# A change to a kernel

A Trainium2 kernel in raw Bass. Each change is traced through the code before it is run; then its result is given, and at the end why.

## The inputs

From the reference program:

~~~python
D_MODEL = 1024
BATCH = 1
SEQ = 256
DEPTH = 1
N_MEM = 256
MEM_HEADS = 4
MEM_HEAD_DIM = 128
MEM_WIDTH = MEM_HEADS * MEM_HEAD_DIM
GDN_HEADS = 4
GDN_HEAD_DIM = 128
GDN_WIDTH = GDN_HEADS * GDN_HEAD_DIM
GDN_CONV = 4
GDN_CHUNK = 64
CONV_WIDTH = 512
SHORT_CONV = 3
N_BRANCH = 3
N_EXPERTS = 32
TOP_K = 4
D_FF_EXPERT = 1024
SWIGLU_LIMIT = 7.0
SWIGLU_ALPHA = 1.702
MOE_BLOCK = 256
LN_EPS = 1e-5
RMS_EPS = 1e-6
DEEPNORM_ALPHA = (2 * DEPTH) ** 0.25
DEEPNORM_BETA = (8 * DEPTH) ** -0.25
IN_SPLIT_SIZES = (3 * GDN_WIDTH, GDN_HEADS, GDN_HEADS, GDN_WIDTH,
                  CONV_WIDTH, CONV_WIDTH, CONV_WIDTH, MEM_WIDTH, N_BRANCH * D_MODEL)
D_IN_PROJ = 3 * GDN_WIDTH + 2 * GDN_HEADS + GDN_WIDTH + 3 * CONV_WIDTH + MEM_WIDTH + N_BRANCH * D_MODEL
kernel_name = 'hybrid_gdn_shortconv_memxattn_moe_deepnorm'
_drawn_inputs = setup_inputs
def setup_inputs(seed: int = 0) -> dict:
    key = jax.random.key(seed)
    ks = jax.random.split(key, 24)
    f32 = jnp.float32
    L = DEPTH
    def nrm(k, shape, scale):
        return jax.random.normal(k, shape, f32) * scale
    dt = jnp.exp(jax.random.uniform(ks[7], (L, GDN_HEADS), f32, float(np.log(1e-3)), float(np.log(1e-1))))
    return {
        'x': nrm(ks[0], (BATCH, SEQ, D_MODEL), 1.0),
        'mem': nrm(ks[1], (BATCH, N_MEM, D_MODEL), 1.0),
        'ln0_g': 1.0 + nrm(ks[2], (D_MODEL,), 0.02),
        'ln0_b': nrm(ks[3], (D_MODEL,), 0.02),
        'w_in': nrm(ks[4], (L, D_MODEL, D_IN_PROJ), D_MODEL ** -0.5),
        'conv_qkv': nrm(ks[5], (L, GDN_CONV, 3 * GDN_WIDTH), GDN_CONV ** -0.5),
        'conv_mix': nrm(ks[6], (L, SHORT_CONV, CONV_WIDTH), SHORT_CONV ** -0.5),
        'a_log': jnp.log(jax.random.uniform(ks[8], (L, GDN_HEADS), f32, 1.0, 16.0)),
        'dt_bias': dt + jnp.log(-jnp.expm1(-dt)),
        'gdn_norm': 1.0 + nrm(ks[9], (L, GDN_HEAD_DIM), 0.02),
        'w_mem_kv': nrm(ks[10], (L, D_MODEL, 2 * MEM_WIDTH), D_MODEL ** -0.5),
        'w_br': nrm(ks[11], (L, N_BRANCH, GDN_WIDTH, D_MODEL), GDN_WIDTH ** -0.5),
        'w_o': nrm(ks[12], (L, D_MODEL, D_MODEL), DEEPNORM_BETA * D_MODEL ** -0.5),
        'ln1_g': 1.0 + nrm(ks[13], (L, D_MODEL), 0.02),
        'ln1_b': nrm(ks[14], (L, D_MODEL), 0.02),
        'w_router': nrm(ks[15], (L, D_MODEL, N_EXPERTS), D_MODEL ** -0.5),
        'b_router': nrm(ks[16], (L, N_EXPERTS), 0.01),
        'w_gate_up': nrm(ks[17], (L, N_EXPERTS, D_MODEL, 2 * D_FF_EXPERT), D_MODEL ** -0.5),
        'b_gate_up': nrm(ks[18], (L, N_EXPERTS, 2 * D_FF_EXPERT), 0.01),
        'w_down': nrm(ks[19], (L, N_EXPERTS, D_FF_EXPERT, D_MODEL), DEEPNORM_BETA * D_FF_EXPERT ** -0.5),
        'b_down': nrm(ks[20], (L, N_EXPERTS, D_MODEL), 0.01),
        'ln2_g': 1.0 + nrm(ks[21], (L, D_MODEL), 0.02),
        'ln2_b': nrm(ks[22], (L, D_MODEL), 0.02),
    }
def setup_inputs(seed=0):
    import zlib
    import numpy as np
    out = dict(_drawn_inputs(seed))
    spreads = {}
    factors = {'gdn_norm': 4.293,
     'b_router': 2.933,
     'b_gate_up': 8.0,
     'b_down': 8.0,
     'ln2_g': 2.751,
     'ln2_b': 2.828}
    for name, (base, spread) in spreads.items():
        noise = np.random.default_rng([zlib.crc32(name.encode()), seed]).standard_normal(out[name].shape)
        drawn = base * np.exp(spread * noise) if base else spread * noise
        out[name] = __import__('jax').numpy.asarray(drawn.astype(out[name].dtype))
    for name, factor in factors.items():
        out[name] = (out[name] * factor).astype(out[name].dtype)
    return out
~~~

## The kernel

This version passes the check below. Parts that the changes do not touch are left out, as marked.

~~~python
from contextlib import ExitStack
import concourse.bass as bass
from concourse import mybir
F32 = mybir.dt.float32
F32R = mybir.dt.float32r
I32 = mybir.dt.int32
U32 = mybir.dt.uint32
BF16 = mybir.dt.bfloat16
ALU = mybir.AluOpType
ACT = mybir.ActivationFunctionType
AX = mybir.AxisListType
P = 128
D = 1024
T = 256
NT = T // P
KD = D // P
H = 4
DH = 128
W = H * DH
NMEM = 256
CHUNK = 64
NPB = NT * H
LEVELS = 6
NE = 32
TOPK = 4
FF = 1024
CAP = 64
EXTRA = T * TOPK // CAP
ITEMS = NE + EXTRA + 1
SLOT = 4096
RAW = 3
PIECE = SLOT // 4
SPLITS = 3
EC = 6
RING = 10
ROUND = 5
ROUNDS = (NE - 2) // ROUND
assert ROUND * EC % RING == 0 and ROUNDS * ROUND == NE - 2
LN_EPS = 1e-5
RMS_EPS = 1e-6
ALPHA = 2 ** 0.25
LIMIT = 7.0
SWIGLU_ALPHA = 1.702
NOT_HERE = 1000.0
BIG = 1e30
C_QKV, C_AB = 0, 3 * W
C_Z = C_AB + 2 * H
C_XC, C_GB, C_GC, C_QM = C_Z + W, C_Z + 2 * W, C_Z + 3 * W, C_Z + 4 * W
C_GL = C_Z + 5 * W
MIXER_SLOTS = (
# ... lines 51 to 55 left out
)
N_MIX = len(MIXER_SLOTS)
GDN_STEPS = (
    ["scalars", "decay", "norms", "scores", "tokens"]
    + [f"{half}{n}" for n in range(LEVELS) for half in ("lx", "xlx")]
    + ["kcum"]
    + [f"{half}{n}" for n in range(T // CHUNK) for half in ("vnew", "state")]
    + ["onorm"]
)
def mixer_schedule():
    order = [("memT", n) for n in range(4)]
    order += [("km", 0), ("ln", 0, 0), ("km", 1), ("ln", 0, 1), ("km", 2), ("km", 3)]
    order += [("hT", t, j) for t in range(NT) for j in range(2)] + [("ab", 0)]
    order += [("vm", n) for n in range(NT)]
    order += [("qkv", n) for n in range(5)] + [("g", "scalars")]
    order += [("qkv", n) for n in range(5, 9)] + [("g", "decay")]
    order += [("qkv", n) for n in range(9, 12)]
    attention = [("score", 0), ("score", 1), ("score", 2), ("score", 3), ("pT", 0), ("pT", 1), ("ym", 0),
                 ("pT", 2), ("ym", 1), ("pT", 3), ("ym", 2), ("ym", 3)]
    long = [(kind, n) for kind in ("z", "xc", "gc", "gb", "qm") for n in range(4)]
    g = [s for s in GDN_STEPS if s not in ("scalars", "decay")]
    for unit in long:
        order += [unit, ("g", g.pop(0))]
    for n in range(KD):
        order += [("gate", 2, n)] + ([("g", g.pop(0))] if g else [])
        order += attention[:2] if n < 6 else []
        attention = attention[2:]
    assert not g and not attention
    for b in (2, 1, 0):
        order += [("gate", b, n) for n in range(KD)] if b < 2 else []
        for n in range(KD):
            order += [("br", b, n)] + ([("sum", n)] if b == 0 else [])
        order += [("ya", 0)] if b == 2 else []
    for n in range(2):
        order += [("wo", n, t) for t in range(NT)]
    for t in range(NT):
        order += [("ln", 1, t)] + [("x1T", t, j) for j in range(2)] + [("logits", t)]
    order += [("rank", 0)]
    out, q = [("prep", n) for n in range(SPLITS)], 0
    uses = {}
# ... lines 96 to 109 left out
SCHEDULE, PIECES_OF = mixer_schedule()
NOT_UNITS = ("g", "prep", "ln", "ya", "sum")
UNITS = [s for s in SCHEDULE if s[0] not in NOT_UNITS]
BANKS = 3
def hybrid_layer(nc, x, mem, ln0_g, ln0_b, w_in, conv_qkv, conv_mix, a_log, dt_bias, gdn_norm,
                 w_mem_kv, w_br, w_o, ln1_g, ln1_b, w_router, b_router, w_gate_up, b_gate_up,
                 w_down, b_down, ln2_g, ln2_b, out):
    with ExitStack() as ctx:
        def sb(name, shape, dt=F32, scope=ctx):
            return scope.enter_context(nc.sbuf_tensor(name, shape, dt))
        def sem(name):
            return ctx.enter_context(nc.semaphore(name))
        ps = [ctx.enter_context(nc.psum_tensor(f"bank{n}", [P, 512], F32)) for n in range(8)]
        class Space:
            def __init__(self, tensor, size):
                self.tensor, self.size, self.used = tensor, size, 0
            def at(self, start, *shape):
                n = 1
                for k in shape:
                    n *= k
                assert start + n <= self.size, (start + n, self.size)
                a = self.tensor[:, start:start + n]
                if len(shape) == 2:
                    a = a.rearrange("p (a b) -> p a b", b=shape[1])
                return a
            def new(self, *shape):
                a, n = self.at(self.used, *shape), 1
                for k in shape:
                    n *= k
                self.used += n
                return a
# ... lines 141 to 144 left out
        ident = sb("ident", [P, P])
        ones = sb("ones", [P, P])
        block_upper = sb("block_upper", [P, P])
        block_ones = sb("block_ones", [P, P])
        negmask = sb("negmask", [P, P])
        before = sb("before", [P, P])
# ... lines 151 to 157 left out
        top_i = sb("top_i", [P, NT, 8], U32)
        ids_i = sb("ids_i", [1, ITEMS], I32)
        count_i = sb("count_i", [1, 1], I32)
        tiny = Space(sb("tiny", [P, 188]), 188)
        ln_stats = [[tiny.new(6) for _ in range(2)] for _ in range(NT)]
        ln_mv, ln_std, ln_rstd = tiny.new(NT, 2), tiny.new(NT), tiny.new(NT)
        eps_ln, eps_rms = tiny.new(1), tiny.new(1)
        pre_g, beta = tiny.new(NT, H), tiny.new(NT, H)
        t_a, t_b, t_c = tiny.new(NT, H), tiny.new(NT, H), tiny.new(NT, H)
        g_log, ea = tiny.new(NT, H), tiny.new(H)
        gcum, bexp, kend_s = tiny.new(NT, H), tiny.new(NT, H), tiny.new(NT, H)
        chunk_decay = tiny.new(NPB, 2)
        s_max, s_neg, s_sum, s_rec = (tiny.new(H, NT) for _ in range(4))
        o_ss, o_rs = tiny.new(NPB), tiny.new(NPB)
        early = ExitStack()
        EARLY = 22000
        e = Space(sb("early", [P, EARLY], scope=early), EARLY)
        R = 1024
        o_pad = e.used; qkv_pad = e.new(12, T + 3)
        squares = e.at(o_pad, 2 * H, T)
# ... lines 178 to 181 left out
        qT, kT, vT = qkvT[:, 0:H, :], qkvT[:, H:2 * H, :], qkvT[:, 2 * H:3 * H, :]
# ... lines 183 to 187 left out
        LT = e.new(NPB, P)
        kend = e.new(NPB, P)
        o_gb = e.used + H * T
        zs, gb, xc, qm = (e.new(H, T) for _ in range(4))
# ... lines 192 to 194 left out
        pT = e.at(upad_o, H, T)
        DEAD = e.used
        o_x = e.used; X, XT = e.new(NPB, P), e.new(NPB, P)
        lnp0 = e.at(o_x, 2, D)
        merged = e.at(o_x, KD, T)
        o_mem = e.used; mem_tok = e.new(NT, D)
        g_rows, beta_rows = e.at(o_mem, NPB, P), e.at(o_mem + R, NPB, P)
        probs = e.at(o_mem, H, 2 * T).rearrange("p h (t m) -> p h t m", t=NT)
        gates = e.at(o_mem, KD, T)
        GATED = e.used
        act_hi, act_lo = (sb(n, [P, KD, T], F32R, early) for n in ("act_hi", "act_lo"))
# ... lines 206 to 208 left out
        LATE = 36700
# ... lines 210 to 221 left out
        logits, el, mask = l.new(NT, NE), l.new(NT, NE), l.new(NT, NE)
# ... lines 223 to 234 left out
        x1T = l.at(l.used - KD * T, KD, T)
        RING_SLOTS = [raw[:, n, :] for n in range(RAW)] + first_slots + late_slots
# ... lines 237 to 249 left out
        split_lo = {"dve": sem("split_lo_dve"), "pool": sem("split_lo_pool")}
# ... lines 251 to 257 left out
        ln_var, ln_root, ln_done = sem("ln_var"), sem("ln_root"), sem("ln_done")
        conv_done, silu_done = sem("conv_done"), sem("silu_done")
        g_pe, g_dve, g_act, g_pool = sem("g_pe"), sem("g_dve"), sem("g_act"), sem("g_pool")
        ab_split, ab_act, ab_dve = sem("ab_split"), sem("ab_act"), sem("ab_dve")
        g_dve_scal, g_dve_sq = sem("g_dve_scal"), sem("g_dve_sq")
# ... lines 263 to 266 left out
        sum_ready, sum_hi, sum_split = sem("sum_ready"), sem("sum_hi"), sem("sum_split")
# ... lines 268 to 279 left out
        def bank_of(u):
            return unit_at[u] % BANKS
        def turn_of(u):
            return unit_at[u] // BANKS + 1
# ... lines 284 to 289 left out
                else:
                    v = u[:-1] + (1,) if u[0] in ("vm", "wo") else u
                    piece_end[q] = (bank_full[bank_of(v)], turn_of(v))
        def lo_engine(q):
            return "pool" if q % 2 == 0 else "dve"
        def piece_views(q):
            n, j = q // 4, q % 4
            kind = MIXER_SLOTS[n][0]
            flat, hi, lo = raw[:, n % RAW, :], w_hi[:, q % SPLITS, :], w_lo[:, q % SPLITS, :]
            if kind == "br":
                k, src = H, flat.rearrange("p (k n) -> p k n", k=H)[:, :, 2 * P * j:2 * P * (j + 1)]
            elif MIXER_SLOTS[n] == ("kv", W) or kind == "wo":
                k, src = 2, flat.rearrange("p (k n) -> p k n", k=KD)[:, 2 * j:2 * j + 2, :]
            else:
                k, src = KD, flat.rearrange("p (k n) -> p k n", k=KD)[:, :, P * j:P * (j + 1)]
            return src, hi.rearrange("p (k n) -> p k n", k=k), lo.rearrange("p (k n) -> p k n", k=k)
        def as_f32(a):
            return a.bitcast(F32)
        GP, GD, GA = {}, {}, {}
        gp = gd = ga = 0
        for name in GDN_STEPS:
            gp += 1
            GP[name] = gp
            ga += {"decay": 3, "norms": 1, "tokens": 1, "kcum": 1, "onorm": 1}.get(name, 1 if name.startswith("lx") else 0)
            GA[name] = ga
            gd += {"scalars": 1, "decay": 1, "norms": 1, "scores": 1, "tokens": 1, "onorm": 2}.get(
                name, 1 if name.startswith(("xlx", "vnew", "state")) else 0)
            GD[name] = gd
        def act_gdn(act, name):
            a = nc.scalar
            if name == "decay":
                act.wait_ge(g_dve, GD["decay"])
                for n in range(2):
                    a.activation(expg[:, H * n:H * n + H, :].rearrange("p a b -> p (a b)"), ps[4 + n][:, :], ACT.Exp)
                a.activation(bexp, gcum, ACT.Exp).then_inc(g_act, 1)
                a.activation(kend_s, kend_s, ACT.Exp).then_inc(g_act, 1)
                a.activation(decayT, decayT, ACT.Exp).then_inc(g_act, 1)
            elif name == "norms":
                act.wait_ge(g_pe, GP["norms"])
                for n in range(4):
                    ins = a.activation(squares[:, 2 * n:2 * n + 2, :].rearrange("p a b -> p (a b)"), ps[4 + n][:, :],
                                       ACT.Sqrt, bias=eps_rms[:, 0:1])
                ins.then_inc(g_act, 1)
            elif name == "tokens":
                act.wait_ge(g_pe, GP["tokens"])
                act.wait_ge(g_act, GA["decay"])
                for p in range(NPB):
                    ins = a.activation(kend[:, p, :], ps[4 + p // 4][:, (p % 4) * P:(p % 4 + 1) * P], ACT.Copy,
                                       scale=kend_s[:, p // H, p % H:p % H + 1])
                ins.then_inc(g_act, 1)
            elif name.startswith("lx"):
                act.wait_ge(g_pe, GP[name])
                for n in range(2):
                    ins = a.copy(T1[:, H * n:H * n + H, :].rearrange("p a b -> p (a b)"), ps[4 + n][:, :])
                ins.then_inc(g_act, 1)
            elif name == "kcum":
                act.wait_ge(g_pe, GP[name])
                for n in range(2):
                    ins = a.mul(nkcT_of(n), ps[4 + n][:, :].rearrange("p (a b) -> p a b", b=P), -1.0)
                ins.then_inc(g_act, 1)
            elif name == "onorm":
                act.wait_ge(g_dve, GD["state3"] + 1)
                a.activation(o_rs, o_ss, ACT.Sqrt, bias=eps_rms[:, 0:1], scale=1.0 / DH).then_inc(g_act, 1)
        def nkcT_of(t):
            return nkcT[:, :, t * P:(t + 1) * P]
        def pt4(h):
            return pT[:, 2 * (h % 2):2 * (h % 2) + 2, :]
        def pe_gdn(pe, name):
            mm, tr = nc.tensor.matmul, nc.tensor.transpose
            def out4(n):
                return ps[4 + n // 4][:, (n % 4) * P:(n % 4 + 1) * P]
            def chunk_T(a, p):
                return a[:, p % H, (p // H) * P:(p // H + 1) * P]
            if name == "scalars":
                pe.wait_ge(g_dve_scal, 1)
                pe.wait_ge(consts, 3)
                mm(ps[3][:, 0:NPB], block_upper[:], g_log, start=True, stop=True)
                ins = mm(ps[3][:, NPB:2 * NPB], block_ones[:], g_log, start=True, stop=True)
            elif name == "decay":
                pe.wait_ge(g_dve, GD["scalars"])
                for p in range(NPB):
                    mm(out4(p), g_rows[:, p, :], block_upper[:], start=True, stop=True)
                for p in range(NPB):
                    ins = mm(out4(NPB + p), beta_rows[:, p, :], ident[:], start=True, stop=True)
            elif name == "norms":
                pe.wait_ge(g_dve_sq, 1)
                pe.wait_ge(g_dve, GD["decay"])
                pe.wait_ge(g_act, GA["decay"])
                for n in range(4):
                    ins = mm(ps[4 + n][:, :], ones[:], squares[:, 2 * n:2 * n + 2, :].rearrange("p a b -> p (a b)"), start=True, stop=True)
            elif name == "scores":
                pe.wait_ge(g_dve, GD["norms"])
                for p in range(NPB):
                    mm(out4(p), chunk_T(kT, p), chunk_T(kT, p), start=True, stop=True)
                for p in range(NPB):
                    ins = mm(out4(NPB + p), chunk_T(kT, p), chunk_T(qT, p), start=True, stop=True)
            elif name == "tokens":
                pe.wait_ge(g_dve, GD["scores"])
                for p in range(NPB):
                    tr(out4(p), chunk_T(kT, p), ident[:])
                for p in range(NPB):
                    ins = tr(out4(NPB + p), chunk_T(vT, p), ident[:])
            elif name.startswith("lx"):
                n = int(name[2:])
                pe.wait_ge(g_pool, n + 1)
                pe.wait_ge(g_dve, GD["tokens"] if n == 0 else GD[f"xlx{n - 1}"])
                pe.wait_ge(g_act, GA["tokens"])
                for p in range(NPB):
                    ins = mm(out4(p), LTs[n % 2][:, p, :], X[:, p, :], start=True, stop=True)
# ... lines 399 to 440 left out
        def dve_gdn(v, name, step):
            d = nc.vector
            def flat(a):
                return a.rearrange("p a b -> p (a b)")
            if name == "scalars":
                v.wait_ge(g_pe, GP[name])
                step(d.tensor_copy(gcum, ps[3][:, 0:NPB].rearrange("p (t h) -> p t h", t=NT)))
                d.tensor_tensor(kend_s, ps[3][:, NPB:2 * NPB].rearrange("p (t h) -> p t h", t=NT), gcum,
                                ALU.subtract).then_inc(g_dve, 1)
            elif name == "decay":
                v.wait_ge(g_pe, GP[name])
                for p in range(NPB):
                    d.scalar_tensor_tensor(out=decayT[:, p, :], in0=ps[4 + p // 4][:, (p % 4) * P:(p % 4 + 1) * P],
                                           scalar=gcum[:, p // H, p % H:p % H + 1], in1=negmask[:],
                                           op0=ALU.subtract, op1=ALU.add)
                for n in range(2):
                    ins = d.tensor_copy(flat(LT[:, H * n:H * n + H, :]), ps[6 + n][:, :])
                ins.then_inc(g_dve, 1)
            elif name == "norms":
                v.wait_ge(g_act, GA["decay"])
                step(d.tensor_tensor(bexp, bexp, beta, ALU.mult))
                step(d.tensor_copy(chunk_decay, expg[:, :, CHUNK - 1::CHUNK]))
                v.wait_ge(g_act, GA[name])
                step(d.reciprocal(squares, squares))
                d.tensor_tensor(kT, kT, squares[:, H:2 * H, :], ALU.mult)
                d.scalar_tensor_tensor(out=flat(qT), in0=flat(qT), scalar=DH ** -0.5, in1=flat(squares[:, 0:H, :]),
                                       op0=ALU.mult, op1=ALU.mult).then_inc(g_dve, 1)
            elif name == "scores":
                v.wait_ge(g_pe, GP[name])
                step(d.tensor_tensor(LT, LT, decayT, ALU.mult))
                for n in range(2):
# ... lines 472 to 478 left out
                for t in range(NT):
                    ins = d.tensor_tensor(qv[:, t, :, :], qv[:, t, :, :], ev[:, t, :, :], ALU.mult)
                ins.then_inc(g_dve, 1)
            elif name == "tokens":
                for a in (X, XT):
                    step(d.tensor_copy(a, ident[:].rearrange("p (a n) -> p a n", a=1).broadcast_to([P, NPB, P])))
                v.wait_ge(g_pe, GP[name])
                for p in range(NPB):
                    o = ps[6 + p // 4][:, (p % 4) * P:(p % 4 + 1) * P]
# ... lines 488 to 538 left out
        def wait_copied(eng, kind, count):
            units = [u for u in UNITS if u[0] == kind][:count]
            for b in range(BANKS):
                turns = [turn_of(u) for u in units if bank_of(u) == b]
                if turns:
                    eng.wait_ge(bank_free[b], max(turns))
        def prep_lo(eng, ops, q, who):
            if lo_engine(q) == who:
                src, hi, lo = piece_views(q)
                eng.wait_ge(split_hi, q + 1)
                ops.tensor_tensor(lo, src, as_f32(hi), ALU.subtract).then_inc(split_lo[who], 1)
        def slot_dma(sp, n):
            kind, c = MIXER_SLOTS[n]
            dst = raw[:, n % RAW, :]
            if kind == "br":
                dst, src = dst.rearrange("p (k n) -> p k n", k=H), w_br[0, c].rearrange("(k p) n -> p k n", p=P)
            else:
                m = {"kv": w_mem_kv, "in": w_in, "wo": w_o}[kind][0]
                dst = dst.rearrange("p (k n) -> p k n", k=KD)
                src = m.rearrange("(k p) n -> p k n", p=P)[:, :, c:c + W]
            if n >= RAW:
                raw_spent(sp, n - RAW)
            sp.dma_start(dst, src).then_inc(raw_in[n % RAW], 16)
        def raw_spent(sp, n):
            for who in split_lo:
                sp.wait_ge(split_lo[who], 2 * (n + 1))
        def chunk_dma(sp, c, gu, dn, dst, landed):
            if c < 4:
                src = gu.rearrange("(k p) n -> p k n", p=P)[:, 2 * c:2 * c + 2, :]
                dst = dst.rearrange("p (k n) -> p k n", k=2)
            else:
                src = dn.rearrange("(k p) n -> p k n", p=P)[:, 4 * (c - 4):4 * (c - 4) + 4, :]
                dst = dst.rearrange("p (k n) -> p k n", k=4)
            sp.dma_start(dst, src).then_inc(landed, 16)
        RING_IN = raw_in + first_in + late_in
        MIXER_FILLS = [len(range(r, N_MIX, RAW)) if r < RAW else 0 for r in range(RING)]
        def ring_place(m, rounds=0):
            r = m % RING
            fill = m // RING + 1 + MIXER_FILLS[r]
            return RING_SLOTS[r], RING_IN[r], (rounds * (ROUND * EC // RING) + fill) * 16
        def item_places(i, rounds=0):
            return [ring_place(EC * i + c, rounds) for c in range(EC)]
        def further_places(i):
            return [(slot, landed, 16 * i + (count - 16 * (NE - 1))) for slot, landed, count in item_places(NE - 1)]
        def chunk_spent(eng, m, items=0):
            i, c = items + m // EC, m % EC
            if c == 3:
                eng.wait_ge(gu_done, i + 1)
            elif c == 5:
                eng.wait_ge(down_done, i + 1)
            else:
                eng.wait_ge(chunks_used, 4 * i + (c + 1 if c < 3 else 4))
# ... lines 591 to 593 left out
            def bcast(dst, src, done):
                sp.dma_start(dst, src).then_inc(done, 16)
# ... lines 596 to 647 left out
        def _(pool):
            chain = [0]
            def step(ins):
                chain[0] += 1
                ins.then_inc(pool_chain, 1)
                pool.wait_ge(pool_chain, chain[0])
# ... lines 654 to 683 left out
            MASK_LEVEL = {("g", "tokens"): 0}
# ... lines 685 to 707 left out
        def _(act):
            chain = [0]
            a = nc.scalar
            def step(ins):
                chain[0] += 1
                ins.then_inc(act_chain, 1)
                act.wait_ge(act_chain, chain[0])
# ... lines 715 to 723 left out
            def ln_root_of(n, t):
                act.wait_ge(ln_var, NT * n + t + 1)
                a.activation(ln_std[:, t:t + 1], ln_mv[:, t, 1:2], ACT.Sqrt, bias=eps_ln[:, 0:1]).then_inc(ln_root, 1)
            def bank(u, n=T):
                return ps[bank_of(u)][:, 0:n]
            def silu(n):
                act.wait_ge(conv_done, n + 1)
                a.activation(qkvT[:, n, :], qkvT[:, n, :], ACT.Silu).then_inc(silu_done, 1)
            act.wait_ge(consts, 2)
            for s in SCHEDULE:
# ... lines 734 to 737 left out
                if kind == "prep":
                    q = s[1]
                    n = q // 4
                    act.wait_ge(raw_in[n % RAW], 16 * (n // RAW + 1))
                    if q >= SPLITS:
                        act.wait_ge(*piece_end[q - SPLITS])
                        act.wait_ge(split_lo[lo_engine(q - SPLITS)], 2 * ((q - SPLITS) // 4) + (q - SPLITS) % 4 // 2 + 1)
                    src, hi, _ = piece_views(q)
                    a.copy(hi, src).then_inc(split_hi, 1)
                elif kind == "memT":
# ... lines 748 to 826 left out
            def item(i):
                act.wait_ge(gate_cut, i + 1)
                a.activation(sig1, gate1, ACT.Sigmoid, scale=SWIGLU_ALPHA).then_inc(sig_done, 1)
                act.wait_ge(hid_turned, i + 1)
                a.copy(hidT.rearrange("p a b -> p (a b)"), ps[3][:, :]).then_inc(hid_copied, 1)
                act.wait_ge(down_done, i + 1)
                a.copy(y_tok[0:64, :], ps[3][0:64, :]).then_inc(y_copied, 1)
# ... lines 834 to 841 left out
        def _(pe):
            mm = nc.tensor.matmul
            tr = nc.tensor.transpose
            def piece(q):
                n, j = q // 4, q % 4
                pe.wait_ge(split_lo[lo_engine(q)], 2 * n + j // 2 + 1)
                _, hi, lo = piece_views(q)
                return hi, lo
            def three(o, l_hi, l_lo, r_hi, r_lo, start, stop):
                mm(o, l_hi, r_hi, start=start, stop=False)
                mm(o, l_hi, r_lo, start=False, stop=False)
                return mm(o, l_lo, r_hi, start=False, stop=stop)
            def project(s, rhs_hi, rhs_lo, c=0, nk=KD):
                hi, lo = piece(PIECES_OF[s][-1])
                for k in range(nk):
                    ins = three(ps[bank_of(s)][:, 0:T], hi[:, k, c * P:(c + 1) * P], lo[:, k, c * P:(c + 1) * P],
                                rhs_hi[:, k, :], rhs_lo[:, k, :], k == 0, k == nk - 1)
                ins.then_inc(bank_full[bank_of(s)], 1)
            def project_rows(s, lhs_hi, lhs_lo):
                both = [s, s[:-1] + (1,)]
                for j, q in enumerate(PIECES_OF[s]):
                    hi, lo = piece(q)
                    for kk in range(2):
                        k = 2 * j + kk
                        for t, u in enumerate(both):
                            ins = three(ps[bank_of(u)][:, :], lhs_hi[:, k, t * P:(t + 1) * P], lhs_lo[:, k, t * P:(t + 1) * P],
                                        hi[:, kk, :], lo[:, kk, :], k == 0, k == KD - 1)
                            if k == KD - 1:
                                ins.then_inc(bank_full[bank_of(u)], 1)
                    if j < 3:
                        ins.then_inc(joint_piece, 1)
            pe.wait_ge(consts, 1)
            for s in SCHEDULE:
# ... lines 875 to 899 left out
                elif kind in ("hT", "x1T"):
                    t, j = s[1:]
                    pe.wait_ge(ln_done, t + 1 if kind == "hT" else NT + t + 1)
                    for k in range(4):
                        ins = tr(bk[:, k * P:(k + 1) * P], hx[:, t, (4 * j + k) * P:(4 * j + k + 1) * P], ident[:])
                    ins.then_inc(bank_full[b], 1)
                elif kind == "ab":
                    pe.wait_ge(rows_in, 48)
                    tr(ps[3][:, 0:61], small_rows[0:61, :], ident[0:61, 0:61]).then_inc(cols_turned, 1)
                    wait_copied(pe, "hT", 4)
                    pe.wait_ge(ab_split, 2)
# ... lines 911 to 916 left out
                elif kind in ("qkv", "z", "xc", "gc", "gb", "qm", "gate"):
                    project(s, act_hi, act_lo)
                elif kind == "score":
                    if s[1] == 0:
                        wait_copied(pe, "qm", 4)
                    for t in range(NT):
                        ins = mm(bk[:, t * T:(t + 1) * T], qm[:, s[1], t * P:(t + 1) * P], kmT[:, s[1], :],
                                 start=True, stop=True)
# ... lines 925 to 931 left out
                elif kind == "ym":
                    wait_copied(pe, "pT", s[1] + 1)
                    for m in range(2):
                        ins = mm(bk[:, 0:T], vm[:, m, s[1] * DH:(s[1] + 1) * DH], pt4(s[1])[:, m, :],
                                 start=(m == 0), stop=(m == 1))
                    ins.then_inc(bank_full[b], 1)
                elif kind == "br":
                    if s[2] == 0:
                        if s[1] == 2:
                            wait_copied(pe, "ym", 4)
                        if s[1] == 1:
                            pe.wait_ge(yb_split, 1)
# ... lines 944 to 946 left out
                    project(s, src_hi[:, f:f + H, :], src_lo[:, f:f + H, :], c=s[2] % 2, nk=H)
                elif kind == "wo":
                    if s[2] == 0:
                        pe.wait_ge(sum_split, KD)
                        project_rows(s, act_hi, act_lo)
                elif kind == "logits":
                    t = s[1]
                    wait_copied(pe, "x1T", 2 * t + 2)
                    pe.wait_ge(router_in, 32)
                    for k in range(KD):
# ... lines 957 to 966 left out
            def gather(first=0, last=KD):
                for k in range(first, last):
                    for t in range(NT):
                        ins = mm(ps[0][:, k * CAP:(k + 1) * CAP], hx[:, t, k * P:(k + 1) * P], onehot[:, t, :],
                                 start=(t == 0), stop=(t == NT - 1))
                if last == KD:
                    ins.then_inc(gathered, 1)
# ... lines 974 to 997 left out
            def turn_hidden(i):
                pe.wait_ge(hid_done, i + 1)
                for c in range(4):
                    ins = tr(ps[3][:, c * P:(c + 1) * P], h_tok[:, c * P:(c + 1) * P], ident[:])
                ins.then_inc(hid_turned, 1)
            def down(i, places):
                pe.wait_ge(hid_copied, i + 1)
                for q in range(2):
                    slot, landed, count = places[4 + q]
                    pe.wait_ge(landed, count)
                    w = slot.rearrange("p (k n) -> p k n", k=4)
                    for kk in range(4):
                        for c in range(2):
                            ins = mm(ps[3][64 * c:64 * c + 64, :], hidT[:, kk, 64 * q:64 * q + 64],
                                     w[:, kk, c * 512:(c + 1) * 512], start=(q == 0 and kk == 0), stop=(q == 1 and kk == 3))
                    ins.then_inc(chunks_used if q < 1 else down_done, 1)
            def turn_scatter(i):
                pe.wait_ge(y_copied, 2 * i + 2)
                for t in range(NT):
                    ins = tr(ps[3][:, t * P:(t + 1) * P], onehot_w[:, t, :], ident[:])
                ins.then_inc(sc_turned, 1)
            def scatter_add(i):
                pe.wait_ge(sc_copied, i + 1)
                for t in range(NT):
                    for c in range(2):
                        ins = mm(ps[4 + 2 * t + c][:, :], scatter[64 * c:64 * c + 64, t * P:(t + 1) * P],
                                 y_tok[64 * c:64 * c + 64, :], start=False, stop=True, skip_group_check=True)
                ins.then_inc(item_done, 1)
# ... lines 1026 to 1057 left out
            def item(i, places):
                gate_up(i, places)
                scatter_add(i - 1)
                turn_hidden(i)
                gather(6, KD)
                down(i, places)
# ... lines 1064 to 1071 left out
        def _(v):
            d = nc.vector
            chain = [0]
            def step(ins):
                chain[0] += 1
                ins.then_inc(dve_chain, 1)
                v.wait_ge(dve_chain, chain[0])
            def half_stats(t, c):
                return d.bn_stats(ln_stats[t][c], hx[:, t, 512 * c:512 * c + 512])
            def layer_norm(n, t, params):
                xt = hx[:, t, :]
                both = tiny.at(12 * t, 12)
                d.bn_aggr(ln_mv[:, t, :], both).then_inc(ln_var, 1)
                v.wait_ge(ln_root, NT * n + t + 1)
                step(d.reciprocal(ln_rstd[:, t:t + 1], ln_std[:, t:t + 1]))
                v.wait_ge(ln_var, NT * n + t + 1)
                step(d.tensor_scalar(xt, xt, ln_mv[:, t, 0:1], ln_rstd[:, t:t + 1], ALU.subtract, ALU.mult))
                step(d.tensor_tensor(xt, xt, params[:, 0, :], ALU.mult))
                d.tensor_tensor(xt, xt, params[:, 1, :], ALU.add).then_inc(ln_done, 1)
                v.wait_ge(ln_done, NT * n + t + 1)
            v.wait_ge(ab_in, 16)
            step(d.tensor_copy(w_ab_hi[:], w_ab[:]))
            d.tensor_tensor(w_ab_lo[:], w_ab[:], as_f32(w_ab_hi[:]), ALU.subtract).then_inc(ab_split, 2)
            hi_parts = 0
            for s in SCHEDULE:
# ... lines 1097 to 1128 left out
                def full():
                    v.wait_ge(bank_full[bank_of(s)], turn_of(s))
# ... lines 1131 to 1158 left out
                elif kind == "ab":
# ... lines 1160 to 1165 left out
                    for t in range(NT):
                        step(d.tensor_tensor(pre_g[:, t, :], ab[:, t, 0:H], adt[:, 1, :], ALU.add))
                    d.tensor_copy(beta, ab[:, :, H:2 * H]).then_inc(free, 1)
                    v.wait_ge(free, turn_of(s))
                    step(d.tensor_scalar(t_a, pre_g, -1.0, None, ALU.mult))
                    d.tensor_tensor(t_b, t_a, pre_g, ALU.min).then_inc(ab_dve, 1)
                    step(d.tensor_scalar(t_c, pre_g, 0.0, None, ALU.max))
                elif kind == "vm" and s[1] == 1:
                    v.wait_ge(ab_act, 2)
                    step(d.tensor_tensor(t_c, t_c, t_b, ALU.add))
                    for t in range(NT):
                        step(d.scalar_tensor_tensor(out=g_log[:, t, :], in0=t_c[:, t, :], scalar=-1.0, in1=ea,
                                                    op0=ALU.mult, op1=ALU.mult))
                    d.tensor_copy(g_rows.rearrange("p (t h) n -> p t h n", t=NT),
                                  g_log.rearrange("p t (h a) -> p t h a", a=1).broadcast_to([P, NT, H, P]))
                    d.tensor_copy(beta_rows.rearrange("p (t h) n -> p t h n", t=NT),
                                  beta.rearrange("p t (h a) -> p t h a", a=1).broadcast_to([P, NT, H, P])).then_inc(g_dve_scal, 1)
                elif kind == "gc":
                    full()
                    if s[1] == 0:
                        wait_copied(v, "xc", 4)
                        v.wait_ge(pads, 1)
                    d.tensor_tensor(upad[:, s[1], 2:2 + T], bk[:, 0:T], xc[:, s[1], :], ALU.mult).then_inc(free, 1)
                elif kind == "gb":
                    c = s[1]
# ... lines 1191 to 1270 left out
            def expert_row(i):
                return d.tensor_scalar(e_row[0:NE, :], part_iota[0:NE, 0:CAP], ids[0:NE, bass.ds(i, 1)], None, ALU.is_equal)
            def one_hots(i):
                for t in range(NT):
                    ins = d.tensor_scalar(onehot[:, t, :], slot_iota[:, 0:CAP], ranks[:, t, bass.ds(i, 1)], None, ALU.is_equal)
                ins.then_inc(onehots, 1)
            def weighted_one_hots(i):
                for t in range(NT):
                    d.tensor_scalar(onehot_w[:, t, :], slot_iota, ranks[:, t, bass.ds(i, 1)],
                                    weights[:, t, bass.ds(i, 1)], ALU.is_equal, ALU.mult)
            def copy_tokens():
                d.tensor_copy(x_slotT.rearrange("p a b -> p (a b)"), ps[0][:, :]).then_inc(tokens_in, 1)
            def hidden(i):
                v.wait_ge(gu_done, i + 1)
                d.tensor_scalar(gate1, ps[1][:, :], LIMIT, None, ALU.min).then_inc(gate_cut, 1)
                d.tensor_scalar(up1, ps[2][:, :], LIMIT, -LIMIT, ALU.min, ALU.max).then_inc(up_cut, 1)
                v.wait_ge(up_cut, i + 1)
                v.wait_ge(gate_cut, i + 1)
                d.scalar_tensor_tensor(out=up1, in0=up1, scalar=1.0, in1=gate1, op0=ALU.add, op1=ALU.mult).then_inc(up_gate, 1)
                v.wait_ge(up_gate, i + 1)
                v.wait_ge(sig_done, i + 1)
                d.tensor_tensor(h_tok, up1, sig1, ALU.mult).then_inc(hid_done, 1)
            def copy_y(i):
                v.wait_ge(down_done, i + 1)
                d.tensor_copy(y_tok[64:128, :], ps[3][64:128, :]).then_inc(y_copied, 1)
            def copy_scatter(i):
                v.wait_ge(sc_turned, i + 1)
                d.tensor_copy(scatter, ps[3][:, 0:T]).then_inc(sc_copied, 1)
# ... lines 1299 to 1348 left out
_INS = ['x', 'mem', 'ln0_g', 'ln0_b', 'w_in', 'conv_qkv', 'conv_mix', 'a_log', 'dt_bias', 'gdn_norm',
        'w_mem_kv', 'w_br', 'w_o', 'ln1_g', 'ln1_b', 'w_router', 'b_router', 'w_gate_up', 'b_gate_up',
        'w_down', 'b_down', 'ln2_g', 'ln2_b']
_OUTS = [((1, T, D), 'float32')]
def kernel(**inputs):
# ... lines 1354 to 1359 left out
    for name in _INS:
        a = _np.ascontiguousarray(inputs[name])
        arrays[f"in_{name}_dram"] = a
        args.append(nc.dram_tensor(f"in_{name}_dram", a.shape, _mybir.dt.from_np(a.dtype), kind="ExternalInput").ap())
    for i, (shape, dtype) in enumerate(_OUTS):
        dt = _mybir.dt.from_np(_np.dtype(dtype))
        args.append(nc.dram_tensor(f"out_{i}_dram", shape, dt, kind="ExternalOutput").ap())
# ... lines 1367 to 1370 left out
~~~

## The check

Each version is built for the chip and then run in the instruction-level simulator with its race detector on. The run must end, and the outputs must be finite and agree with the reference within bounds. A version can fail by a data race, a semaphore race, a deadlock, NaN or inf, wrong values, a read of memory that it has not written, or a refusal by the build. The simulator fills memory that was never written with NaN and refuses most reads of bytes that still belong to an earlier tile.

## Change 1, to the kernel above

~~~diff
--- before.py
+++ after.py
@@ -56,7 +56,7 @@
 )
 N_MIX = len(MIXER_SLOTS)
 GDN_STEPS = (
-    ["scalars", "decay", "norms", "scores", "tokens"]
+    ["scalars", "decay", "norms", "lengths", "scores", "tokens"]
     + [f"{half}{n}" for n in range(LEVELS) for half in ("lx", "xlx")]
     + ["kcum"]
     + [f"{half}{n}" for n in range(T // CHUNK) for half in ("vnew", "state")]
@@ -67,19 +67,23 @@
     order += [("km", 0), ("ln", 0, 0), ("km", 1), ("ln", 0, 1), ("km", 2), ("km", 3)]
     order += [("hT", t, j) for t in range(NT) for j in range(2)] + [("ab", 0)]
     order += [("vm", n) for n in range(NT)]
-    order += [("qkv", n) for n in range(5)] + [("g", "scalars")]
-    order += [("qkv", n) for n in range(5, 9)] + [("g", "decay")]
-    order += [("qkv", n) for n in range(9, 12)]
-    attention = [("score", 0), ("score", 1), ("score", 2), ("score", 3), ("pT", 0), ("pT", 1), ("ym", 0),
-                 ("pT", 2), ("ym", 1), ("pT", 3), ("ym", 2), ("ym", 3)]
+    order += [("qkv", 0), ("g", "scalars"), ("qkv", 1), ("qkv", 2), ("g", "decay")]
+    order += [("qkv", n) for n in range(3, 12)]
+    g = [s for s in GDN_STEPS if s not in ("scalars", "decay")]
     long = [(kind, n) for kind in ("z", "xc", "gc", "gb", "qm") for n in range(4)]
-    g = [s for s in GDN_STEPS if s not in ("scalars", "decay")]
+    order += [long.pop(0) for _ in range(2)]
     for unit in long:
-        order += [unit, ("g", g.pop(0))]
+        order += [unit]
+        if unit not in (("xc", 0), ("xc", 2)):
+            order += [("g", g.pop(0))]
+        if unit[0] == "qm":
+            order += [("score", unit[1])]
+    attention = [("pT", 0), ("pT", 1), ("ym", 0), ("pT", 2), ("ym", 1), ("pT", 3), ("ym", 2), ("ym", 3)]
     for n in range(KD):
-        order += [("gate", 2, n)] + ([("g", g.pop(0))] if g else [])
-        order += attention[:2] if n < 6 else []
-        attention = attention[2:]
+        order += [("gate", 2, n)]
+        order += [("g", s) for s in g[:2 if len(g) > KD - n else 1]]
+        g = g[2 if len(g) > KD - n else 1:]
+        order += [attention.pop(0)]
     assert not g and not attention
     for b in (2, 1, 0):
         order += [("gate", b, n) for n in range(KD)] if b < 2 else []
@@ -88,8 +92,9 @@
         order += [("ya", 0)] if b == 2 else []
     for n in range(2):
         order += [("wo", n, t) for t in range(NT)]
+    order += [("ln", 1, t) for t in range(NT)]
     for t in range(NT):
-        order += [("ln", 1, t)] + [("x1T", t, j) for j in range(2)] + [("logits", t)]
+        order += [("x1T", t, j) for j in range(2)] + [("logits", t)]
     order += [("rank", 0)]
     out, q = [("prep", n) for n in range(SPLITS)], 0
     uses = {}
@@ -158,7 +163,7 @@
         top_i = sb("top_i", [P, NT, 8], U32)
         ids_i = sb("ids_i", [1, ITEMS], I32)
         count_i = sb("count_i", [1, 1], I32)
-        tiny = Space(sb("tiny", [P, 188]), 188)
+        tiny = Space(sb("tiny", [P, 204]), 204)
         ln_stats = [[tiny.new(6) for _ in range(2)] for _ in range(NT)]
         ln_mv, ln_std, ln_rstd = tiny.new(NT, 2), tiny.new(NT), tiny.new(NT)
         eps_ln, eps_rms = tiny.new(1), tiny.new(1)
@@ -169,6 +174,7 @@
         chunk_decay = tiny.new(NPB, 2)
         s_max, s_neg, s_sum, s_rec = (tiny.new(H, NT) for _ in range(4))
         o_ss, o_rs = tiny.new(NPB), tiny.new(NPB)
+        inv_norm = tiny.new(NT, 2 * H)
         early = ExitStack()
         EARLY = 22000
         e = Space(sb("early", [P, EARLY], scope=early), EARLY)
@@ -198,7 +204,6 @@
         lnp0 = e.at(o_x, 2, D)
         merged = e.at(o_x, KD, T)
         o_mem = e.used; mem_tok = e.new(NT, D)
-        g_rows, beta_rows = e.at(o_mem, NPB, P), e.at(o_mem + R, NPB, P)
         probs = e.at(o_mem, H, 2 * T).rearrange("p h (t m) -> p h t m", t=NT)
         gates = e.at(o_mem, KD, T)
         GATED = e.used
@@ -290,8 +295,11 @@
                 else:
                     v = u[:-1] + (1,) if u[0] in ("vm", "wo") else u
                     piece_end[q] = (bank_full[bank_of(v)], turn_of(v))
+        LO_ENGINE = ["pool" if q % 2 == 0 or MIXER_SLOTS[q // 4][0] == "br" else "dve" for q in range(4 * N_MIX)]
         def lo_engine(q):
-            return "pool" if q % 2 == 0 else "dve"
+            return LO_ENGINE[q]
+        def lo_count(q, who=None):
+            return LO_ENGINE[:q + 1].count(who or LO_ENGINE[q])
         def piece_views(q):
             n, j = q // 4, q % 4
             kind = MIXER_SLOTS[n][0]
@@ -312,7 +320,7 @@
             GP[name] = gp
             ga += {"decay": 3, "norms": 1, "tokens": 1, "kcum": 1, "onorm": 1}.get(name, 1 if name.startswith("lx") else 0)
             GA[name] = ga
-            gd += {"scalars": 1, "decay": 1, "norms": 1, "scores": 1, "tokens": 1, "onorm": 2}.get(
+            gd += {"scalars": 1, "decay": 1, "norms": 1, "lengths": 1, "scores": 1, "tokens": 1, "onorm": 2}.get(
                 name, 1 if name.startswith(("xlx", "vnew", "state")) else 0)
             GD[name] = gd
         def act_gdn(act, name):
@@ -326,10 +334,8 @@
                 a.activation(decayT, decayT, ACT.Exp).then_inc(g_act, 1)
             elif name == "norms":
                 act.wait_ge(g_pe, GP["norms"])
-                for n in range(4):
-                    ins = a.activation(squares[:, 2 * n:2 * n + 2, :].rearrange("p a b -> p (a b)"), ps[4 + n][:, :],
-                                       ACT.Sqrt, bias=eps_rms[:, 0:1])
-                ins.then_inc(g_act, 1)
+                a.activation(inv_norm.rearrange("p t h -> p (t h)"), ps[4][:, 0:2 * NPB], ACT.Sqrt,
+                             bias=eps_rms[:, 0:1]).then_inc(g_act, 1)
             elif name == "tokens":
                 act.wait_ge(g_pe, GP["tokens"])
                 act.wait_ge(g_act, GA["decay"])
@@ -358,6 +364,8 @@
             mm, tr = nc.tensor.matmul, nc.tensor.transpose
             def out4(n):
                 return ps[4 + n // 4][:, (n % 4) * P:(n % 4 + 1) * P]
+            def spread(a, t, n):
+                return a[:, t, n:n + 1].broadcast_to([P, P])
             def chunk_T(a, p):
                 return a[:, p % H, (p // H) * P:(p // H + 1) * P]
             if name == "scalars":
@@ -368,17 +376,25 @@
             elif name == "decay":
                 pe.wait_ge(g_dve, GD["scalars"])
                 for p in range(NPB):
-                    mm(out4(p), g_rows[:, p, :], block_upper[:], start=True, stop=True)
+                    mm(out4(p), spread(g_log, p // H, p % H), block_upper[:], start=True, stop=True)
                 for p in range(NPB):
-                    ins = mm(out4(NPB + p), beta_rows[:, p, :], ident[:], start=True, stop=True)
+                    ins = mm(out4(NPB + p), spread(beta, p // H, p % H), ident[:], start=True, stop=True)
             elif name == "norms":
                 pe.wait_ge(g_dve_sq, 1)
                 pe.wait_ge(g_dve, GD["decay"])
                 pe.wait_ge(g_act, GA["decay"])
-                for n in range(4):
-                    ins = mm(ps[4 + n][:, :], ones[:], squares[:, 2 * n:2 * n + 2, :].rearrange("p a b -> p (a b)"), start=True, stop=True)
+                for t in range(NT):
+                    for n in range(2 * H):
+                        ins = mm(ps[4][:, t * 2 * H + n:t * 2 * H + n + 1], squares[:, n, t * P:(t + 1) * P], ones[:, 0:1],
+                                 start=True, stop=True)
+            elif name == "lengths":
+                pe.wait_ge(g_dve, GD["norms"])
+                for n in range(2 * H):
+                    for t in range(NT):
+                        ins = mm(ps[4 + n // 2][:, (n % 2) * T + t * P:(n % 2) * T + (t + 1) * P],
+                                 spread(inv_norm, t, n), ident[:], start=True, stop=True)
             elif name == "scores":
-                pe.wait_ge(g_dve, GD["norms"])
+                pe.wait_ge(g_dve, GD["lengths"])
                 for p in range(NPB):
                     mm(out4(p), chunk_T(kT, p), chunk_T(kT, p), start=True, stop=True)
                 for p in range(NPB):
@@ -461,10 +477,17 @@
                 step(d.tensor_tensor(bexp, bexp, beta, ALU.mult))
                 step(d.tensor_copy(chunk_decay, expg[:, :, CHUNK - 1::CHUNK]))
                 v.wait_ge(g_act, GA[name])
-                step(d.reciprocal(squares, squares))
-                d.tensor_tensor(kT, kT, squares[:, H:2 * H, :], ALU.mult)
-                d.scalar_tensor_tensor(out=flat(qT), in0=flat(qT), scalar=DH ** -0.5, in1=flat(squares[:, 0:H, :]),
-                                       op0=ALU.mult, op1=ALU.mult).then_inc(g_dve, 1)
+                d.reciprocal(inv_norm, inv_norm).then_inc(g_dve, 1)
+            elif name == "lengths":
+                v.wait_ge(g_pe, GP[name])
+                for n in range(2):
+                    o = flat(kT)[:, 512 * n:512 * n + 512]
+                    d.tensor_tensor(o, o, ps[6 + n][:, :], ALU.mult)
+                for n in range(2):
+                    o = flat(qT)[:, 512 * n:512 * n + 512]
+                    ins = d.scalar_tensor_tensor(out=o, in0=o, scalar=DH ** -0.5, in1=ps[4 + n][:, :],
+                                                 op0=ALU.mult, op1=ALU.mult)
+                ins.then_inc(g_dve, 1)
             elif name == "scores":
                 v.wait_ge(g_pe, GP[name])
                 step(d.tensor_tensor(LT, LT, decayT, ALU.mult))
@@ -561,7 +584,7 @@
             sp.dma_start(dst, src).then_inc(raw_in[n % RAW], 16)
         def raw_spent(sp, n):
             for who in split_lo:
-                sp.wait_ge(split_lo[who], 2 * (n + 1))
+                sp.wait_ge(split_lo[who], lo_count(4 * n + 3, who))
         def chunk_dma(sp, c, gu, dn, dst, landed):
             if c < 4:
                 src = gu.rearrange("(k p) n -> p k n", p=P)[:, 2 * c:2 * c + 2, :]
@@ -741,7 +764,7 @@
                     act.wait_ge(raw_in[n % RAW], 16 * (n // RAW + 1))
                     if q >= SPLITS:
                         act.wait_ge(*piece_end[q - SPLITS])
-                        act.wait_ge(split_lo[lo_engine(q - SPLITS)], 2 * ((q - SPLITS) // 4) + (q - SPLITS) % 4 // 2 + 1)
+                        act.wait_ge(split_lo[lo_engine(q - SPLITS)], lo_count(q - SPLITS))
                     src, hi, _ = piece_views(q)
                     a.copy(hi, src).then_inc(split_hi, 1)
                 elif kind == "memT":
@@ -843,8 +866,7 @@
             mm = nc.tensor.matmul
             tr = nc.tensor.transpose
             def piece(q):
-                n, j = q // 4, q % 4
-                pe.wait_ge(split_lo[lo_engine(q)], 2 * n + j // 2 + 1)
+                pe.wait_ge(split_lo[lo_engine(q)], lo_count(q))
                 _, hi, lo = piece_views(q)
                 return hi, lo
             def three(o, l_hi, l_lo, r_hi, r_lo, start, stop):
@@ -857,10 +879,12 @@
                     ins = three(ps[bank_of(s)][:, 0:T], hi[:, k, c * P:(c + 1) * P], lo[:, k, c * P:(c + 1) * P],
                                 rhs_hi[:, k, :], rhs_lo[:, k, :], k == 0, k == nk - 1)
                 ins.then_inc(bank_full[bank_of(s)], 1)
-            def project_rows(s, lhs_hi, lhs_lo):
+            def project_rows(s, lhs_hi, lhs_lo, sums=False):
                 both = [s, s[:-1] + (1,)]
                 for j, q in enumerate(PIECES_OF[s]):
                     hi, lo = piece(q)
+                    if sums:
+                        pe.wait_ge(sum_split, 2 * j + 2)
                     for kk in range(2):
                         k = 2 * j + kk
                         for t, u in enumerate(both):
@@ -947,8 +971,7 @@
                     project(s, src_hi[:, f:f + H, :], src_lo[:, f:f + H, :], c=s[2] % 2, nk=H)
                 elif kind == "wo":
                     if s[2] == 0:
-                        pe.wait_ge(sum_split, KD)
-                        project_rows(s, act_hi, act_lo)
+                        project_rows(s, act_hi, act_lo, s[1] == 0)
                 elif kind == "logits":
                     t = s[1]
                     wait_copied(pe, "x1T", 2 * t + 2)
@@ -1085,9 +1108,10 @@
                 v.wait_ge(ln_root, NT * n + t + 1)
                 step(d.reciprocal(ln_rstd[:, t:t + 1], ln_std[:, t:t + 1]))
                 v.wait_ge(ln_var, NT * n + t + 1)
-                step(d.tensor_scalar(xt, xt, ln_mv[:, t, 0:1], ln_rstd[:, t:t + 1], ALU.subtract, ALU.mult))
-                step(d.tensor_tensor(xt, xt, params[:, 0, :], ALU.mult))
-                d.tensor_tensor(xt, xt, params[:, 1, :], ALU.add).then_inc(ln_done, 1)
+                step(d.scalar_tensor_tensor(out=xt, in0=xt, scalar=ln_mv[:, t, 0:1], in1=params[:, 0, :],
+                                            op0=ALU.subtract, op1=ALU.mult))
+                d.scalar_tensor_tensor(out=xt, in0=xt, scalar=ln_rstd[:, t:t + 1], in1=params[:, 1, :],
+                                       op0=ALU.mult, op1=ALU.add).then_inc(ln_done, 1)
                 v.wait_ge(ln_done, NT * n + t + 1)
             v.wait_ge(ab_in, 16)
             step(d.tensor_copy(w_ab_hi[:], w_ab[:]))
@@ -1174,12 +1198,9 @@
                     v.wait_ge(ab_act, 2)
                     step(d.tensor_tensor(t_c, t_c, t_b, ALU.add))
                     for t in range(NT):
-                        step(d.scalar_tensor_tensor(out=g_log[:, t, :], in0=t_c[:, t, :], scalar=-1.0, in1=ea,
-                                                    op0=ALU.mult, op1=ALU.mult))
-                    d.tensor_copy(g_rows.rearrange("p (t h) n -> p t h n", t=NT),
-                                  g_log.rearrange("p t (h a) -> p t h a", a=1).broadcast_to([P, NT, H, P]))
-                    d.tensor_copy(beta_rows.rearrange("p (t h) n -> p t h n", t=NT),
-                                  beta.rearrange("p t (h a) -> p t h a", a=1).broadcast_to([P, NT, H, P])).then_inc(g_dve_scal, 1)
+                        ins = d.scalar_tensor_tensor(out=g_log[:, t, :], in0=t_c[:, t, :], scalar=-1.0, in1=ea,
+                                                     op0=ALU.mult, op1=ALU.mult)
+                    ins.then_inc(g_dve_scal, 1)
                 elif kind == "gc":
                     full()
                     if s[1] == 0:
~~~

### Trace

**Step 1. Hunks in order.**
- `GDN_STEPS` gains `"lengths"`. `mixer_schedule` moves `scalars` and `decay` earlier, puts each `("score", n)` behind its `qm` unit, and re-deals the GDN steps over `gate 2`. Both `("ln", 1, t)` units precede the `x1T` units.
- `tiny` goes from 188 to 204 words, with the new `inv_norm` of (NT, 2H). `g_rows` and `beta_rows` go.
- `LO_ENGINE` and `lo_count` are new: all `br` low pieces go to the pool. `raw_spent`, ACT's `prep` and PE's `piece` use `lo_count`.
- `gd` gains a count for `lengths`. ACT's `norms` becomes one Sqrt of `ps[4][:, 0:16]`.
- PE: `spread` feeds `decay` and `lengths`; `norms` becomes 16 one-column matmuls; `scores` waits on `lengths`.
- DVE: `norms` takes a reciprocal of `inv_norm`; `lengths` scales `kT` and `qT` from banks 4 to 7.
- `project_rows` waits on `sum_split` per piece.
- `layer_norm` becomes two fused operations.
- `g_log` loses its steps and its row copies.

**Step 2. Do the schedule's counts close?** `GDN_STEPS` has 6 + 12 + 1 + 8 + 1 = 28 names; 26 remain in `g`. `long` has 20 units, and two (`z0`, `z1`) are popped first. The other 18 units give 16 GDN steps, because `xc0` and `xc2` give none: `norms` at `z2`, `lengths` at `z3`, `scores` at `xc1`, `tokens` at `xc3`, and the twelve `lx`/`xlx` steps from `gc0` to `qm3`. Ten remain. In the gate loop n=0 has 10 > 8 and takes 2, n=1 has 8 > 7 and takes 2, and n=2 has 6 > 6 false and takes 1, as do the rest through n=7. That makes 10, and `attention` gives 8 pops. `assert not g and not attention` holds.

**Step 3. `tiny`.** `inv_norm` is 2 × 8 = 16 words, and 188 + 16 = 204. It fits if the old total was at most 188, which the passing `assert` in `at` guarantees.

**Step 4. Early `scalars` and `decay`.** PE `scalars` waits `g_dve_scal >= 1`, now posted by the second `g_log` write. VectorE is a strict FIFO, and each write only reads `t_c` and `ea`, so dropping the steps between two disjoint rows breaks no dependency. `spread(g_log, t, h)` is [128, 128] with column step 0, holding the same values as `g_rows[:, p, :]`. `beta` is written by the DVE before it waits on `free` and then by ACT's Sigmoid, for which the DVE waits (`ab_act` at 2) before `g_dve_scal`; PE `decay` waits `GD["scalars"]`, later still. The placement of `decayT` and `expg` is left out; nothing is concluded about it.

**Step 5. `norms` and `lengths` numerically.** Each `norms` matmul has stationary `squares[:, n, tP:(t+1)P]` and moving `ones[:, 0:1]`, giving the column of per-token sums. The columns t·8 + n run from 0 to 15. Each `start=True` clears only bits, not data, as the Trainium skill's PSUM page states, so the columns survive one another. The Sqrt reads exactly those 16 columns. The reciprocal waits `GA["norms"]`, then increments `g_dve`.

`lengths` writes bank 4 + n//2: q heads 0 to 3 land in banks 4 and 5, k heads 4 to 7 in banks 6 and 7. DVE reads `ps[6 + n]` for `kT` and `ps[4 + n]` for `qT`, two heads of 256 each: aligned. The bank 4 rewrite waits `GD["norms"]`, which follows the Sqrt. Each DVE operation has one PSUM tensor input. This is closed as far as printed; the shared increment of `ins` in `pe_gdn` is left out.

**Step 6. `lo_count`.** For a non-`br` slot at the beginning, q=0 gives pool 1, q=1 dve 1, q=2 pool 2, q=3 dve 2, the old values. For `br`, all four are pool: `raw_spent` then waits the pool's count through 4n+3 and a dve count that is already due. Each semaphore is raised by one engine in order. `prep_lo` still selects by `lo_engine`. Closed.

**Step 7. `sum_split`.** Piece j uses k = 2j and 2j+1 and waits for 2j+2: 2, 4, 6, 8. That matches one increment per `sum` in order, with the increments themselves left out. The second `wo` column follows a wait for 8. No cycle, since `sum` units precede `wo`.

**Step 8. `layer_norm`.** (x − mean)·g, then ·rstd + b, is the same value. The first is stepped before the second, `ln_rstd` is stepped, and `ln_var` is waited on before `ln_mv` is read. Closed.

**Step 9. The moved `score`.** The new order around the units is `qm0, g lx4, score0, qm1, g xlx4, score1, qm2, g lx5, score2, qm3, g xlx5, score3`. The PE branch is untouched by the diff: `if s[1] == 0: wait_copied(pe, "qm", 4)`. Does score 0 then wait for something PE has yet to do?

`wait_copied` takes `units = [u for u in UNITS if u[0] == kind][:count]`, so all four `qm` units, and per bank does `eng.wait_ge(bank_free[b], max(turns))`. Let `qm0` have unit index i. The units are then qm0 = i, score0 = i+1, qm1 = i+2, score1 = i+3, qm2 = i+4, score2 = i+5, qm3 = i+6. With three banks, qm3 shares bank i mod 3 with qm0, and its turn is i//3 + 3, while qm0's is i//3 + 1. For that bank PE waits `bank_free >= i//3 + 3`.

`bank_free` rises once per freed unit, as in `.then_inc(free, 1)` paired with `v.wait_ge(free, turn_of(s))`. At score 0 the bank has had only qm0, so it can reach i//3 + 1. The two missing increments belong to score1 and qm3, whose matmuls follow score 0 on the PE.

**Step 10. Can anything else release it?** A copy of qm3 waits `bank_full` at its turn, raised only by the PE's `project`. The PE executes its stream in order and is held at the wait. In the old order all four `qm` units preceded the first score, so the same wait was satisfiable. Lines 96 to 109 of `mixer_schedule` are left out; they produce `out` with the preps. The printed order puts `score0` before `qm1`.

**Step 11. Weighing.** Steps 2 to 8 yield no printed fault before this point. The PE's wait for four `qm` copies at score 0 is certain on every schedule: PE waits for copies of work it has yet to issue, while the copying engines wait for the PE. DVE then stops on `bank_full`, and the run should end in a deadlock.

Verdict before the run: it deadlocks (chance of passing: 4 in 100).

### Result

The version deadlocked.

~~~text
DeadlockException: Deadlock detected!
simulate(): machine quiescent with 33 timeline(s) still parked — deadlock:
  core 0 I-2556: parked on SemWait { wait: SyncWait { sync_type: semaphore, id: 127, ant_name: Some("bank_free0"), wait_mode: sem_ge_imm, wait_value: Some(16), wait_reg: None }, receive_overhead_ns: 12 }
  core 0 I-5080: parked on SemWait { wait: SyncWait { sync_type: semaphore, id: 126, ant_name: Some("bank_full2"), wait_mode: sem_ge_imm, wait_value: Some(15), wait_reg: None }, receive_overhead_ns: 7 }
  core 0 I-598: parked on SemWait { wait: SyncWait { sync_type: semaphore, id: 120, ant_name: Some("split_hi"), wait_mode: sem_ge_imm, wait_value: Some(41), wait_reg: None }, receive_overhead_ns: 35 }
[cut]
~~~

## Trying a fix

Step 9 found it. The message is cut; I-2556, likely the PE, needs `bank_free0` at 16. By Step 9's order, `qm1` has unit index 45: bank 0, turn 16. `bank_full2` at 15 is `score0`. Each score must wait only for `qm` units through its own number.

~~~diff
--- before.py
+++ after.py
@@ -942,6 +942,5 @@
                     project(s, act_hi, act_lo)
                 elif kind == "score":
-                    if s[1] == 0:
-                        wait_copied(pe, "qm", 4)
+                    wait_copied(pe, "qm", s[1] + 1)
                     for t in range(NT):
                         ins = mm(bk[:, t * T:(t + 1) * T], qm[:, s[1], t * P:(t + 1) * P], kmT[:, s[1], :],
~~~

Score n now waits only for `qm` units that precede it in the PE's stream, so their copies can finish without later PE work. Each score still waits for the `qm` head it reads. The change of order and the bank count stay. The remaining risk is a fault that the deadlock hid: the earlier `decayT` and `expg` writes, or `probs`, may overlap live data through placements left out. A pass is more likely than not. Chance of passing: 77 in 100.

The patched version passed the check.

The run confirms that the deadlock is gone and that no checked fault shows behind it; the patched version was not run on a chip. The patch cures the fault and keeps the interleaving of `qm` and `score` whole. The index 45 holds only if lines 96 to 109 keep the printed order of the units and `unit_at` numbers `UNITS` in that order; these lines are left out, and the two bank counts in the message agree with it. The printed code shows no second place to mend.

## Why change 1 failed

A wait must not need later work of its own queue; the code gives the rule, since PE issues its stream in order and `wait_copied` counts copies of PE's own units. A chip would hang too, as the Trainium skill's page on hangs lists unsatisfiable waits; this was not run.

The trace in hindsight. The forecast of a deadlock was right, and by the real cause. Steps 9 and 10 decided it, and both hold.

Step 9 followed the bank that qm0 and qm3 share. The loop in `wait_copied` meets bank 0 first, so PE parks on the copy of qm1 before it reaches that wait. Both waits are unmeetable for the same reason.

The result settles the doubt in step 10 about lines 96 to 109: they did not restore the old order. Steps 4, 5 and 7 rested partly on left-out lines; the patched version passed with those parts of the change untouched.

To carry over. When a change interleaves units that used to run as a group, re-check each wait that counts the whole group: no unit it counts may stand behind the wait on the same queue, or need work that does.
